# A change to a kernel

A Trainium2 kernel in raw Bass. Each change is traced through the code before it is run; then its result is given, and at the end why.

## The inputs

From the reference program:

~~~python
D_MODEL = 2048
BATCH = 1
SEQ = 512
DEPTH = 1
PLE_DIM = 256
ATT_HEADS = 16
ATT_HD = 64
ATT_W = ATT_HEADS * ATT_HD
ROT_DIM = ATT_HD // 4
ROPE_THETA = 500000.0
DILATION_CFG = ((128, 1), (512, 4), (2048, 16))
HG_HEADS = 8
HG_DK = 128
HG_DV = 128
HG_W = HG_HEADS * HG_DV
HG_F = HG_HEADS * HG_DK
HG_CHUNK = 64
MIX_W = ATT_W + HG_W
SPLITS = (ATT_W, ATT_W, ATT_W, ATT_W,
          HG_F, HG_F, HG_F, HG_W, HG_W)
IN_W = sum(SPLITS)
SPLIT_IDX = [int(i) for i in np.cumsum(SPLITS)[:-1]]
EPS = 1e-6
NEG = -1e30
DEPTH_2 = 2
HEAD_DIM = 128
RET_HEADS = 6
RET_W = RET_HEADS * HEAD_DIM
RET_CHUNK = 128
DIFF_HEADS = 4
DIFF_QK = HEAD_DIM // 2
DIFF_W = DIFF_HEADS * HEAD_DIM
Q_BLOCK = 128
LRU_W = 768
LRU_BLOCKS = 8
LRU_BW = LRU_W // LRU_BLOCKS
CONV_W = 4
LRU_C = 8.0
D_MIX = RET_W + DIFF_W + LRU_W
SPLIT_SIZES = (RET_W, RET_W, RET_W, RET_W,
               DIFF_W, DIFF_W, DIFF_W, DIFF_W,
               LRU_W, LRU_W)
D_IN = sum(SPLIT_SIZES)
def setup_inputs(seed=0):
    out = dict(first_inputs(seed))
    for name, value in second_inputs(seed + 1).items():
        if name != "x":
            out[name + "_2"] = value
    return out
def setup_inputs(seed=0):
    import zlib
    import numpy as np
    out = dict(_drawn_inputs(seed))
    spreads = {}
    factors = {'lb_fwd': 8.0,
     'lb_bwd': 8.0,
     'diff_lambda_k1_2': 2.853,
     'diff_subln_g_2': 3.597,
     'lru_ba_2': 64.0,
     'lru_bx_2': 63.673,
     'lru_conv_b_2': 3.939}
    for name, (base, spread) in spreads.items():
        noise = np.random.default_rng([zlib.crc32(name.encode()), seed]).standard_normal(out[name].shape)
        drawn = base * np.exp(spread * noise) if base else spread * noise
        out[name] = __import__('jax').numpy.asarray(drawn.astype(out[name].dtype))
    for name, factor in factors.items():
        out[name] = (out[name] * factor).astype(out[name].dtype)
    return out
~~~

## The kernel

This version passes the check below. Parts that the changes do not touch are left out, as marked.

~~~python
from contextlib import ExitStack
import numpy as np
import concourse.bass as bass
from concourse import mybir
F32 = mybir.dt.float32
F32R = mybir.dt.float32r
U8 = mybir.dt.uint8
I32 = mybir.dt.int32
ACT = mybir.ActivationFunctionType
ALU = mybir.AluOpType
AX = mybir.AxisListType
P = 128
S = 512
D = 2048
KT = D // P
EPS = 1e-6
NEG = -1e30
ROWS = 36
E_ROW = 16
X_ROW = 14
# ... lines 21 to 27 stand in the diff
HG_HEADS = 8
PAIRS = 8
LAYERS = 2
RET_HEADS, DIF_HEADS, LRU_TILES = 6, 4, 6
LRU_BW = 96
T_PP, T_HGG, T_HG, T_ATT, T_OUT, T_PG, T_L2 = 0, 2, 10, 42, 74, 90, 106
# ... lines 34 to 37 left out
G2_PRE, G2_POST, G2_SUB, CONV_W, CONV_B, BA, BX, LAM = 0, 16, 32, 33, 57, 63, 69, 75
PAR2 = 81
C_INV, C_EPS, C_LAM = 0, 3, 4
CST = 8
LRU_PAIRS = [(a, b) for b in range(LRU_TILES) for a in range(LRU_TILES)
# ... lines 43 to 49 stand in the diff
                 values={4: 0, 7: 1, 11: 2, 15: 3}, turn_late={0: 3}, values_late={0: 2, 2: 3}, last=2, out=3, v_copy=2)
class Tile:
    def __init__(self, c, *terms):
        self.c, self.terms = c, terms
    def plus(self, n):
        return Tile(self.c + n, *self.terms)
    def times(self, k, add=0):
        v = self.c * k + add
        for m, i in self.terms:
            v = i * (m * k) + v
        return v
    def pair(self):
        v = self.c // 2
        for m, i in self.terms:
            v = i * (m // 2) + v
        return v
    @property
    def odd(self):
        return self.c % 2
def build(nc, wt, xT, pT, pos1, pos2, par1, par2, dlam, gw, cst, idn, masks, bias, dec, cmask, out):
    ctx = ExitStack()
    with ctx:
        sems = {}
        def sb(name, shape, dt=F32):
            return ctx.enter_context(nc.sbuf_tensor(name, shape, dt))
        def sem(name):
            if name not in sems:
                sems[name] = ctx.enter_context(nc.semaphore(name))
            return sems[name]
# ... lines 79 to 85 left out
        MIX = sb("mixed", [P, KT, S])
        W = sb("work", [P, ROWS, S])
# ... lines 88 to 90 left out
        MSK = sb("level_masks", [P, 8, P], U8)
        ONES = sb("ones", [P, P])
        IDN = sb("identity", [P, P])
# ... lines 94 to 98 left out
        SM = sb("small", [P, 64])
        PRIME = sb("prime", [1, len(REUSE_SIGNALS) + 1])
        Z = [ctx.enter_context(nc.psum_tensor(f"z{i}", [P, S], F32)) for i in range(2)]
        SC = [ctx.enter_context(nc.psum_tensor(f"scores{i}", [P, S], F32)) for i in range(2)]
        TP = [ctx.enter_context(nc.psum_tensor(f"turned{i}", [P, S], F32)) for i in range(2)]
        OB = ctx.enter_context(nc.psum_tensor("o_bank", [P, S], F32))
        VB = ctx.enter_context(nc.psum_tensor("v_bank", [P, S], F32))
        def row(r, n=1):
            return W[:, r, :] if n == 1 else W[:, r:r + n, :]
        def view(r, off, dims):
            a = W[:]
            return bass.AP(a.tensor, r * S + off, [a.ap[0]] + dims)
        H = 0
        E = E_ROW
# ... lines 113 to 119 stand in the diff
        CTR, STR, CTD, STD, CM, DEC = 29, 30, 31, 32, 33, 34
        NRO = 8
        RA = [0, S, 2 * S - P, 3 * S - 3 * P]
        LTB, LR, LI, LA = 3, 5, 6, 7
        GW, XC = 9, 16
        SPARE = {2: SC[0], 3: SC[1]}
        PG_BANK = {2: SC[0], 3: SC[1]}
        LX_BANK = {2: SC[0], 3: SC[1], 4: TP[0], 5: TP[1]}
# ... lines 128 to 133 left out
        FIRST = {1: [Z[0], Z[1]], 2: [Z[0], VB]}
# ... lines 135 to 137 left out
        def _(sp):
            def load(t):
                sp.dma_start(RAW[:, t.odd, :], wt[t.times(1)]).then_inc(sem("w_raw1" if t.odd else "w_raw0"), 16)
# ... lines 141 to 197 left out
        def _(pe):
            def quarter(t, q, gen=None, spare=None, behind=2):
                bank = Z[t.odd] if spare is None else spare
# ... lines 201 to 204 left out
                        pe.wait_ge(sem("z_free"), t.times(1, 1 - T_HGG - behind))
                pe.wait_ge(sem("l_ready"), t.times(4, q + 1))
                for k in range(4 * q, 4 * q + 4):
                    if gen is not None:
                        pe.wait_ge(sem("u_ready"), gen * 16 + k + 1)
                    for n, (w, u) in enumerate(((WH, UH), (WH, UL), (WL, UH))):
                        mm = pe.matmul(bank[:], w[:, k, :], u[:, k, :], start=(k == 0 and n == 0),
                                       stop=(k == KT - 1 and n == 2))
                mm.then_inc(sem("w_free"), 1)
            def three_tiles(t, gen):
                pe.wait_ge(sem("z_free"), t.times(1, -T_HGG))
                for q in range(4):
                    pe.wait_ge(sem("l_ready"), t.times(4, 8 + q + 1))
                    for k in range(4 * q, 4 * q + 4):
# ... lines 219 to 222 left out
                        for x, bank in enumerate((Z[0], Z[1], SC[0])):
                            for n, (w, u) in enumerate(((hi, UH), (hi, UL), (lo, UH))):
                                mm = pe.matmul(bank[:], w[x], u[:, k, :], start=(k == 0 and n == 0),
                                               stop=(k == KT - 1 and n == 2))
                    mm.then_inc(sem("w_free"), 3)
            def pair_step(t, k, gen, block=1):
                q = k // 4
                if k == 0:
                    pe.wait_ge(sem("z_free"), t.times(1, -T_HGG if block == 1 else -T_HGG - 1))
# ... lines 232 to 237 left out
                for x in range(2):
                    for n, (w, u) in enumerate(((hi, UH), (hi, UL), (lo, UH))):
                        mm = pe.matmul(FIRST[block][x][:], w[x], u[:, k, :], start=(k == 0 and n == 0),
                                       stop=(k == KT - 1 and n == 2))
                if k % 4 == 3:
                    mm.then_inc(sem("w_free"), 2)
# ... lines 244 to 246 left out
            def third_tiles(t):
                for s in range(2):
                    for q in range(4):
                        quarter(t.plus(2 + s), q, spare=None if s else OUT_BANK)
            def sum_rows(src, bank, wait, done):
                pe.wait_ge(*wait)
                pe.matmul(bank[:], ONES[:], src, start=True, stop=True).then_inc(sem(done), 1)
            def sum_rows_last(n):
                pe.wait_ge(sem("sq_used"), PRIMED + n + 15)
                pe.matmul(OB[:], ONES[:], row(ACC), start=True, stop=False)
                pe.wait_ge(sem("sq_ready"), n + 16)
                pe.matmul(OB[:], ONES[:], row(SQ1), start=False, stop=True).then_inc(sem("sq_used"), 1)
            def turn_v(src, wait, done, bank=TP[0]):
                pe.wait_ge(*wait)
# ... lines 261 to 308 stand in the diff
                    mm.then_inc(sem("hav_done"), 1)
                if p == 14:
                    sum_rows(row(HSQ), TP[1], (sem("hsq_ready"), j + 1), "hss_done")
            def att_scores(j, a):
                for hd in range(2):
                    u = 2 * a + hd
                    pe.wait_ge(sem("sm_done"), PRIMED + j * 8 + max(u - 1, 0))
                    o = 64 * hd
                    pe.matmul(SC[hd][:], row(QT)[o:o + 64, a * P:(a + 1) * P], row(KTR)[o:o + 64, :],
                              start=True, stop=True).then_inc(sem("s_done"), 1)
            def att_values(j, a, bank=OB):
                if a == 0:
                    pe.wait_ge(sem("vn_ready"), j + 1)
                    if bank is OB:
                        pe.wait_ge(sem("att_done"), PRIMED + j)
                for hd in range(2):
                    pe.wait_ge(sem(f"pte{hd}"), PRIMED + j * 4 + a + 1)
                for c in range(4):
                    for hd in range(2):
                        mm = pe.matmul(bank[64 * hd:64 * hd + 64, a * P:(a + 1) * P],
                                       row(VN)[:, c * P + 64 * hd:c * P + 64 * hd + 64],
                                       row(PT + hd)[:, c * P:(c + 1) * P], start=(c == 0), stop=(c == 3))
                mm.then_inc(sem("av_done"), 1)
            def att_turn(j, a):
                for hd in range(2):
                    pe.wait_ge(sem("p_ready"), j * 8 + 2 * a + hd + 1)
                    pe.wait_ge(sem(f"pte{hd}"), PRIMED + j * 4 + a)
                    for c in range(4):
                        mm = pe.transpose(TP[hd][:, c * P:(c + 1) * P], row(PRB + hd)[:, c * P:(c + 1) * P], IDN[:])
                    mm.then_inc(sem("pt_done"), 1)
# ... lines 339 to 353 left out
            def ret_work(j, p, b):
# ... lines 355 to 363 left out
                if p == 6:
# ... lines 365 to 367 left out
                    for c in range(4):
                        mm = pe.matmul(OB[:, c * P:S], row(VN)[:, c * P:(c + 1) * P], view(0, RA[c], [[1, S - c * P]]),
# ... lines 370 to 373 left out
                if p == 9:
                    pe.wait_ge(sem("ra_ready"), PRIMED + j * 4 + 4)
                    for g in range(2):
                        use = [n for n, (x, y) in enumerate(LRU_PAIRS) if y == b]
                        for n in use:
                            mm = pe.matmul(SC[g][:], view(GW, (g * NG + n) * P, [[1, P]]), row(XC + LRU_PAIRS[n][0]),
# ... lines 380 to 388 left out
            def dif_values(j, a):
# ... lines 390 to 393 left out
                for c in range(a + 1):
                    mm = pe.matmul(OB[:, a * P:(a + 1) * P], row(VN)[:, c * P:(c + 1) * P],
                                   row(PT)[:, c * P:(c + 1) * P], start=(c == 0), stop=(c == a))
                mm.then_inc(sem("dav_done"), 1)
            def dif_turn(j, a):
                pe.wait_ge(sem("dp_ready"), j * 4 + a + 1)
                pe.wait_ge(sem("dpte"), PRIMED + j * 4 + a)
                for c in range(a + 1):
                    mm = pe.transpose(TP[0][:, c * P:(c + 1) * P], row(PRB)[:, c * P:(c + 1) * P], IDN[:])
# ... lines 403 to 422 left out
            def step(t, work=None, j=None, between={}, behind=(2, 2, 2, 2), **kw):
                for p in range(16):
                    s, q = divmod(p, 4)
                    if t is not None:
                        quarter(t.plus(s), q, behind=behind[s])
                    if work is not None:
                        WORK[work](j, p, **kw)
                    if p in between:
                        between[p]()
# ... lines 432 to 515 left out
        def _(act):
            def high(t, q, taken=None):
                n = t.plus(1)
                act.wait_ge(sem("w_raw1" if n.odd else "w_raw0"), n.pair() * 16 + 16)
                act.wait_ge(sem("w_free"), t.times(4, q + 1) if taken is None else taken)
# ... lines 521 to 528 left out
            def copy(dst, src, done=None, **kw):
                i = act.activation(dst, src, ACT.Copy, **kw)
                if done:
                    i.then_inc(sem(done), 1)
            def inv_root(bank, dst, width, wait, done, out=None):
                act.wait_ge(*wait)
# ... lines 535 to 572 stand in the diff
                if p == 14:
                    act.wait_ge(sem("hg_done"), PRIMED + j)
                    inv_root(TP[1], row(HRO), P, (sem("hss_done"), j + 1), "hro_ready")
            def att_turned(j, a):
                act.wait_ge(sem("pt_done"), PRIMED + j * 8 + 2 * a + 1)
                act.wait_ge(sem("av_done"), PRIMED + j * 4 + a)
                copy(row(PT), TP[0][:], "pte0")
            def att_work(j, p, late=None, at=GROUPED):
                if p in at["softmax"]:
                    a = at["softmax"][p]
                    for hd in range(2):
                        u = 2 * a + hd
                        act.wait_ge(sem("sm_done"), PRIMED + j * 8 + u + 1)
                        act.wait_ge(sem("pt_done"), PRIMED + j * 8 + max(u - 1, 0))
# ... lines 587 to 590 left out
                if p == at["v_copy"]:
                    act.wait_ge(sem("av_done"), PRIMED + j * 4)
# ... lines 593 to 596 left out
            def ret_work(j, p, load=None, b=None, cl=None):
                if p == 9:
                    if cl is not None:
                        act.wait_ge(sem("cl_ready"), cl)
                    for g in range(2):
                        act.wait_ge(sem("gate_done"), j * 2 + g + 1)
                        act.wait_ge(sem("scan_done"), PRIMED + j)
                        act.activation(row(LR + g), SC[g][:], ACT.Exp, bias=SM[:, 32 + 6 * g + b:33 + 6 * g + b],
                                       scale=-1.0).then_inc(sem("gate_read"), 1)
# ... lines 606 to 636 left out
            def dif_root(j):
                inv_root(TP[1], row(NRO), P, (sem("dss_done"), j + 1), "dro_ready")
            def dif_work(j, p, late=None):
                at = GROUPED
                if p in at["softmax"]:
                    a = at["softmax"][p]
                    w = (a + 1) * P
                    for hd in range(2):
# ... lines 645 to 647 left out
                        act.activation(row(PRB + hd)[:, 0:w], row(SMR + hd)[:, 0:w], ACT.Exp, bias=SM[:, hd:hd + 1],
                                       scale=-1.0, accum_out=SM[:, 2 + hd:3 + hd]).then_inc(sem("dexp_done"), 1)
# ... lines 650 to 653 left out
                if p == at["v_copy"]:
                    act.wait_ge(sem("dav_done"), PRIMED + j * 4)
                    act.wait_ge(sem("dv_turned"), j + 1)
                    copy(row(VN), VB[:], "dvn_ready")
                if p in at["turn"]:
                    dif_turned(j, at["turn"][p])
# ... lines 660 to 666 stand in the diff
                        for n in range(4 if q == 0 else 0):
                            high_apart(t.plus(4), n, 0, XV)
                    elif t is not None:
# ... lines 670 to 679 stand in the diff
                        gate_sigmoid(gates + s)
            def operand(t, src, scale=None, new=None, late=None, weights=True, done=None, taken=None):
                act.wait_ge(sem("w_free"), t.times(4))
                for q, (a, b) in enumerate(((0, 8), (8, 12), (12, 14), (14, 16))):
                    if late is not None and a == 14:
                        act.wait_ge(*late)
                    with act.Fori(a, b) as m:
                        if new is not None:
                            act.wait_ge(sem("h_new"), m + 1 + new)
                        if scale is None:
                            act.activation(UH[:, m, :], src[:, m, :], ACT.Copy).then_inc(sem("uh_ready"), 1)
                        else:
                            act.activation(UH[:, m, :], src[:, m, :], ACT.Copy,
                                           scale=scale[:, bass.ds(m, 1)]).then_inc(sem("uh_ready"), 1)
# ... lines 694 to 705 left out
            def out_slots(t, n, gain, root, loads=(), last="next", pair=False):
                def one(tt, m, s, used, first=False, quarters=4, taken=None, bank=None):
# ... lines 708 to 712 left out
                    bank = Z[s] if bank is None else bank
# ... lines 714 to 790 left out
            def sines(n):
                act.wait_ge(sem("angle_ready"), n * 2)
                for r in (COS, SIN):
                    act.activation(row(r), row(r), ACT.Sin).then_inc(sem("table_ready"), 1)
                act.preload_act_table_set("natural_log_exp_and_others")
                act.wait_ge(sem("table_ready"), n * 2)
                act.dma_start(tabs[n * 2 - 2:n * 2].rearrange("n p t -> p n t"), row(COS, 2)).then_inc(sem("tables_out"), 16)
# ... lines 798 to 801 left out
            gate_exps(3, 4)
            next_weights(5)
            gate_exps(5)
            next_weights(6)
            sines(1)
# ... lines 807 to 819 stand in the diff
                step(Tile(T_ATT, (4, i)), gate=i + 8, work="att", j=i - 1, late=i - 2)
            def operand_quarter(q):
                high(Tile(T_OUT), q, 4 * T_OUT + q - 3)
                if q == 2:
                    act.wait_ge(sem("att_done"), PRIMED + 4)
                if q == 3:
                    act.wait_ge(sem("att_done"), PRIMED + PAIRS - 2)
                for m in range(4 * q, min(4 * q + 4, 14)):
                    copy(UH[:, m, :], MIX[:, m, :], "uh_ready")
            def late_tile():
                act.wait_ge(sem("att_done"), PRIMED + PAIRS - 1)
# ... lines 831 to 833 left out
            step(Tile(T_OUT - 4), gate=PAIRS + 7, work="att", j=PAIRS - 2, late=PAIRS - 3, apart=True,
                 between={p: lambda q=q: operand_quarter(q) for p, q in ((13, 0), (14, 1), (15, 2))})
            step(None, work="att", j=PAIRS - 1, late=PAIRS - 2, at=LAST_PAIR, between={0: lambda: operand_quarter(3), 6: late_tile,
                 **{p: lambda q=q: next_output(q) for p, q in ((5, 0), (9, 1), (13, 2))}})
            act.wait_ge(sem("att_done"), PRIMED + PAIRS)
            copy(UH[:, 15, :], MIX[:, 15, :], "uh_ready")
            def layer_params(l):
                for n in range(2):
                    act.wait_ge(sem("lam_dot"), l + 1)
                    act.activation(SM[:, 10 + n:11 + n], SM[:, 8 + n:9 + n], ACT.Exp).then_inc(sem("lam_exp"), 1)
                act.wait_ge(sem("lam_abs"), l + 1)
                act.activation(SM[:, 18:24], SM[:, 12:18], ACT.Exp, scale=-1.0).then_inc(sem("lam_e"), 1)
# ... lines 846 to 854 left out
                act.activation(row(SQ0 + s), (Z[s] if bank is None else bank)[:], ACT.Exp, scale=-1.0).then_inc(sem("z_free"), 1)
# ... lines 856 to 969 left out
        def _(v):
            def wait_apart(name, value):
                value = value if isinstance(value, int) else v.to_reg(value)
                v.wait_ge(sem("ones_set"), 1)
                v.wait_ge(sem(name), value)
# ... lines 975 to 977 left out
                v.tensor_tensor(dst, (Z[t.odd] if bank is None else bank)[:], row(RSTD), ALU.mult).then_inc(sem("z_free"), 1)
            def sigmoid_of(r):
                v.tensor_scalar(row(r), row(r), 1.0, None, ALU.add)
                v.drain()
                v.reciprocal(row(r), row(r))
                v.drain()
            def bounded():
                v.drain()
                v.tensor_scalar(row(TM), row(RW), GATE_MIN, None, ALU.max).then_inc(sem("g_bounded"), 1)
            def gate_tile(t, n, dst, bank=None):
                rstd_mul(t, row(RW), bank)
                bounded()
                v.wait_ge(sem("gexp"), n + 1)
                v.tensor_tensor(dst, row(RW), row(TM), ALU.mult)
                v.drain()
            def rotated(t, dst, cos, sin, half, scale):
                z = Z[t.odd]
                v.drain()
                v.wait_ge(sem("w_free"), t.times(4, 4))
                v.scalar_tensor_tensor(out=row(dst), in0=z[:], scalar=scale, in1=row(cos), op0=ALU.mult, op1=ALU.mult)
                for o in range(0, P, half):
                    first = (o // half) % 2 == 0
                    x = o + half if first else o - half
                    i = v.scalar_tensor_tensor(out=row(TM)[o:o + half], in0=z[x:x + half, :], scalar=-scale if first else scale,
                                               in1=row(sin)[o:o + half], op0=ALU.mult, op1=ALU.mult)
                i.then_inc(sem("z_free"), 1)
                v.drain()
                v.tensor_tensor(row(dst), row(dst), row(TM), ALU.add)
            def take_heads(done):
                v.drain()
                v.tensor_copy(row(QT), row(QN))
                v.tensor_copy(row(KTR), row(KN)).then_inc(sem(done), 1)
# ... lines 1010 to 1051 stand in the diff
                    v.drain()
                    dst = MIX[:, j, :]
                    v.scalar_tensor_tensor(out=dst, in0=row(HTMP), scalar=PR1[:, G_HG:G_HG + 1], in1=dst,
                                           op0=ALU.mult, op1=ALU.mult).then_inc(sem("hg_done"), 1)
            def att_turned(j, a):
                v.wait_ge(sem("pt_done"), PRIMED + j * 8 + 2 * a + 2)
                v.wait_ge(sem("av_done"), PRIMED + j * 4 + a)
                v.tensor_copy(row(PT + 1), TP[1][:]).then_inc(sem("pte1"), 1)
            def att_out(j, bank=OB):
                v.wait_ge(sem("av_done"), PRIMED + j * 4 + 4)
                v.tensor_tensor(MIX[:, j + 8, :], bank[:], MIX[:, j + 8, :], ALU.mult).then_inc(sem("att_done"), 1)
            def att_work(j, p, late=None, at=GROUPED):
                if p in at["scores"]:
                    a = at["scores"][p]
                    for hd in range(2):
                        u = 2 * a + hd
                        wait_apart("s_done", j * 8 + u + 1)
                        v.tensor_tensor_reduce(row(SMR + hd), SC[hd][:], row(BIAS + a), -1.0, 3.0e38, ALU.add, ALU.min,
                                               SM[:, hd:hd + 1]).then_inc(sem("sm_done"), 1)
# ... lines 1071 to 1135 left out
            def dif_work(j, p, m=None, late=None):
                at = GROUPED
                if p in at["scores"]:
                    a = at["scores"][p]
                    w = (a + 1) * P
                    for hd in range(2):
                        wait_apart("ds_done", j * 8 + 2 * a + hd + 1)
                        v.tensor_tensor_reduce(row(SMR + hd)[:, 0:w], SC[hd][:, 0:w], row(CM)[:, S - w:S], -1.0, 3.0e38,
                                               ALU.add, ALU.min, SM[:, hd:hd + 1]).then_inc(sem("dsm_done"), 1)
                if p in at["softmax"]:
# ... lines 1146 to 1153 left out
                    v.scalar_tensor_tensor(out=row(PRB)[:, 0:w], in0=row(PRB + 1)[:, 0:w], scalar=SM[:, 6:7],
                                           in1=row(PRB)[:, 0:w], op0=ALU.mult, op1=ALU.add).then_inc(sem("dp_ready"), 1)
                if late is not None and p == at["out"]:
                    dif_out(late, m - 1)
            WORK = {"hg": hg_work, "att": att_work, "ret": ret_work, "dif": dif_work}
            def step(t, rot=None, scales=None, gate=None, hg=None, work=None, j=None, lru=None, take=None, fin=None, open_gate=False, between={}, **kw):
                for p in range(16):
                    s, q = divmod(p, 4)
                    if rot is not None:
                        if p in (3, 7):
                            rotated(t.plus(s), QN if p == 3 else KN, *rot, scales[s])
                        if p == 11:
                            rstd_mul(t.plus(2), row(VTA))
# ... lines 1167 to 1172 stand in the diff
                        lru_gate(t.plus(s), lru + s, s)
                    if work is not None:
                        v.drain()
                        WORK[work](j, p, **kw)
                    if p in between:
# ... lines 1178 to 1184 stand in the diff
                            d = 0 if p == 4 else 2
                            v.tensor_scalar(row(FF if p == 4 else FB), row(SE), LB[:, d + 1, :][:, hg_col(hg)],
                                            LB[:, d, :][:, hg_col(hg)], ALU.mult, ALU.add)
                    if hg is not None and p == 14:
                        hg_prepare(j if work == "hg" else None)
                    if take is not None and p == 13:
                        take_heads(take)
                    if fin is not None and p == 1:
                        v.wait_ge(sem("gexp"), fin + 1)
                        v.tensor_tensor(MIX[:, fin, :], row(RW), row(TM), ALU.mult)
                        v.drain()
                    if gate is not None and p == 15:
                        if open_gate:
                            rstd_mul(t.plus(3), row(RW))
                            bounded()
                        else:
                            gate_tile(t.plus(3), gate[0], MIX[:, gate[1], :])
            def hg_col(i):
                return bass.ds(i, 1)
            def lru_gate(t, n, b):
                gate_tile(t, n, row(RW))
                v.tensor_tensor(MIX[:, 10 + b, :], MIX[:, 10 + b, :], row(RW), ALU.mult).then_inc(sem("lru_done"), 1)
# ... lines 1207 to 1307 left out
            def angles(n):
# ... lines 1309 to 1314 left out
                ang, nn, rr, mm = (row(ANG + r) for r in range(4))
# ... lines 1316 to 1324 left out
                v.scalar_tensor_tensor(out=rr, in0=nn, scalar=-c2, in1=rr, op0=ALU.mult, op1=ALU.add)
                v.drain()
                v.scalar_tensor_tensor(out=rr, in0=nn, scalar=-c3, in1=rr, op0=ALU.mult, op1=ALU.add)
                v.drain()
                v.tensor_scalar(mm, rr, TWO_PI / 4, -TWO_PI, ALU.is_gt, ALU.mult)
                v.drain()
                v.scalar_tensor_tensor(out=mm, in0=rr, scalar=TWO_PI / 4, in1=mm, op0=ALU.add, op1=ALU.add)
                v.drain()
                v.wait_ge(sem("tables_out"), n * 16)
                v.tensor_scalar(dst_c, mm, PI, -PI, ALU.min, ALU.max).then_inc(sem("angle_ready"), 1)
# ... lines 1335 to 1340 stand in the diff
                                ALU.subtract).then_inc(sem("p_split"), 1)
            v.wait_ge(sem("cs_loaded"), 32)
            v.tensor_tensor(SM[:, 0:8], PR1[:, LBF + 8:LBF + 16], PR1[:, LBF:LBF + 8], ALU.subtract)
            v.tensor_tensor(SM[:, 8:16], PR1[:, LBB + 8:LBB + 16], PR1[:, LBB:LBB + 8], ALU.subtract).then_inc(sem("lb_diff"), 1)
            v.drain()
            low(0, W[:, H:H + 16, :], PR1[:, G_PRE:G_PRE + 16], 0, 12)
            v.wait_ge(sem("e_out"), 16)
            low(0, W[:, H:H + 16, :], PR1[:, G_PRE:G_PRE + 16], 12, 16)
            v.wait_ge(sem("masks_loaded"), 16)
            v.tensor_copy(MSK[:].rearrange("p n t -> p (n t)"), MIX[:, 6:8, :].rearrange("p a b -> p (a b)"))
# ... lines 1351 to 1389 left out
            step(None, work="att", j=PAIRS - 1, late=PAIRS - 2, at=LAST_PAIR, fin=15,
                 between={0: lambda: low_quarter(0), 1: lambda: low_quarter(1), 2: lambda: low_quarter(2),
# ... lines 1392 to 1398 left out
                v.wait_ge(sem("z_free"), cnt)
# ... lines 1400 to 1424 left out
            for l in range(LAYERS):
# ... lines 1426 to 1443 left out
                step(Tile(T_L2 + R_RET, (PER_LAYER, l)), rot=(CTR, STR, 64), scales=scr, take="rqt_ready", gate=(gl, 0),
                     between={p: lambda m=m: lru_conv(m, l) for p, m in ((0, 2), (4, 3), (7, 4), (9, 5))})
# ... lines 1446 to 1448 left out
                step(Tile(T_L2 + R_DIF, (PER_LAYER, l)), rot=(CTD, STD, 32), scales=scd, take="dqt_ready",
                     gate=(gl + 6, 6), work="ret", j=l * RET_HEADS + RET_HEADS - 1, m=5)
# ... lines 1451 to 1465 left out
                v.wait_ge(sem("gexp"), gl + 16)
# ... lines 1467 to 1478 left out
            for m in range(POOL_LAST, KT, 2):
# ... lines 1480 to 1482 left out
                for o in range(2):
                    v.tensor_tensor(W[:, m + o, :], W[:, m + o, :], LAST[m + o - POOL_LAST][:],
                                    ALU.add).then_inc(sem("h_last"), 1)
# ... lines 1486 to 1490 left out
def constants():
# ... lines 1492 to 1497 left out
            cst[p, 0] = inv1[p % 32]
        cst[p, 1] = invr[p % 64]
        cst[p, 2] = invd[p % 32]
    cst[:, C_EPS] = EPS
    for l in range(LAYERS):
# ... lines 1503 to 1511 stand in the diff
    count = np.zeros((S, S))
    for w, dil in ((128, 1), (512, 4), (2048, 16)):
        half = (w // 2) // dil
        count += (d % dil == 0) & (np.abs(d) // dil <= half)
    bias = np.where(count > 0, np.log(np.maximum(count, 1)), NEG).astype(np.float32)
    bias = np.ascontiguousarray(bias.reshape(4, P, S).transpose(1, 0, 2))
# ... lines 1518 to 1524 left out
def layout(i):
# ... lines 1526 to 1528 left out
    aq, ak, av, ag, hq, ff, fb, hv, hg = (range(8 * n, 8 * n + 8) for n in range(9))
# ... lines 1530 to 1573 left out
~~~

## The check

Each version is built for the chip and then run in the instruction-level simulator with its race detector on. The run must end, and the outputs must be finite and agree with the reference within bounds. A version can fail by a data race, a semaphore race, a deadlock, NaN or inf, wrong values, a read of memory that it has not written, or a refusal by the build. The simulator fills memory that was never written with NaN and refuses most reads of bytes that still belong to an earlier tile. The race detector takes semaphore waits and drains, with what follows from them, as order. Queue order serves between TensorE's matmuls and transposes, except in the row-tile case below; on another engine it does not order a compute instruction's write after an earlier compute instruction's read, whatever the distance. It also counts as data races, when nothing orders them, two engines on one PSUM bank and 32-partition quadrant, reads included; two matmuls from different row tiles of one tiling mode into one bank and quadrant; and two Pool instructions in which different Q7 cores both read or both write the same 16 partitions, the cores being counted from each operand's start partition. A wait on an engine's compute instruction covers its earlier compute instructions. Most reads of SBUF or PSUM bytes last written under another tensor's name are refused, padding included.

## Change 1, to the kernel above

~~~diff
--- before.py
+++ after.py
@@ -21,7 +21,7 @@
 PRIMED = 1
 POOL_LAST = 10
 GATE_MIN = -42.0
-REUSE_SIGNALS = ("hav_done", "hg_done", "lv_free", "hro_ready", "att_done", "pte0", "pte1", "sm_done", "pt_done", "av_done",
+REUSE_SIGNALS = ("hav_done", "hg_done", "x8_free", "cmp_free", "dia_free", "hro_ready", "att_done", "pte0", "pte1", "sm_done", "pt_done", "av_done",
                  "ra_ready", "ret_done", "dpte", "dsm_done", "dif_done", "dpt_done", "dav_done", "rav_done", "scan_done",
                  "gate_read", "sq_used")
 ATT_W, ATT_HD = 1024, 64
@@ -43,7 +43,7 @@
              if any(max(LRU_BW * n, P * a) < min(LRU_BW * (n + 1), P * (a + 1)) and
                     max(LRU_BW * n, P * b) < min(LRU_BW * (n + 1), P * (b + 1)) for n in range(8))]
 NG = len(LRU_PAIRS)
-LEVEL_AT = {1: 0, 2: 1, 3: 2, 4: 3, 6: 4, 7: 5, 8: 6, 10: 7, 11: 8, 12: 9}
+ROUNDS = 5
 GROUPED = dict(scores={0: 0, 4: 1, 8: 2, 12: 3}, softmax={1: 0, 5: 1, 9: 2, 13: 3}, turn={4: 0, 8: 1, 12: 2},
                values={8: 0, 12: 1}, turn_late={0: 3}, values_late={0: 2, 4: 3}, last=4, sums=5, out=5, v_copy=4)
 LAST_PAIR = dict(scores={0: 0, 2: 1, 6: 2, 10: 3}, softmax={1: 0, 4: 1, 8: 2, 12: 3}, turn={3: 0, 6: 1, 10: 2, 14: 3},
@@ -113,7 +113,10 @@
         SQ0, SQ1, ACC, RSTD = 32, 33, 34, 35
         ANG, COS, SIN = 8, 12, 13
         FB, FF, Q, VT, QB, KF, QF, KB, TT, HVN, AT = 0, 1, 2, 3, 4, 5, 6, 7, 8, 10, 11
-        HSQ, HRO, HTMP, KM, KS, SG, SE = 15, 16, 17, 18, 19, 20, 21
+        HSQ, HRO, HTMP, KS, SG, SE = 15, 16, 17, 19, 20, 21
+        AC = HTMP
+        KM = {1: 22, 2: 18, 3: 26, 4: 22, 5: 18}
+        QM = {1: 23, 2: 24, 3: 27, 4: 23, 5: 24}
         QT, KTR, VTA, QN, KN, RW, TM = 22, 23, 24, 25, 26, 27, 28
         CT1, ST1, BIAS = 29, 30, 31
         SMR, PRB, VN, PT = 0, 2, 4, 5
@@ -261,48 +264,65 @@
                 for c in range(4):
                     mm = pe.transpose(bank[:, c * P:(c + 1) * P], src[:, c * P:(c + 1) * P], IDN[:])
                 mm.then_inc(sem(done), 1)
+            def small_level(j, n, bank, slot):
+                if n == 0:
+                    pe.wait_ge(sem("qk_ready"), j * 5 + 1)
+                else:
+                    pe.wait_ge(sem("cf_ready"), j * ROUNDS + n)
+                    pe.wait_ge(sem("cb_ready"), j * ROUNDS + n)
+                for x in range(0, S, 32):
+                    o, at = x % P, slot * P + x // P * 32
+                    kk = row(KM[n] if n else KS)[:, x:x + 32]
+                    qq = row(QM[n] if n else Q)[:, x:x + 32]
+                    mm = pe.matmul(bank[o:o + 32, at:at + 32], kk, qq, start=True, stop=True)
+                return mm
+            def half_level(j, n):
+                pe.wait_ge(sem("qk_ready"), j * 5 + n - 4)
+                h = 1 << (n - 1)
+                for x in range(0, S, 2 * h):
+                    o = x % P
+                    pe.matmul(VB[o:o + h, x + h:x + 2 * h], row(KF)[:, x:x + h], row(QF)[:, x + h:x + 2 * h],
+                              start=True, stop=True)
+                    mm = pe.matmul(VB[o + h:o + 2 * h, x:x + h], row(KB)[:, x + h:x + 2 * h], row(QB)[:, x:x + h],
+                                   start=True, stop=True)
+                return mm
             def hg_work(j, p):
-                def level(n):
-                    pe.wait_ge(sem("qk_ready"), j * 9 + max(n, 1))
-                    if 1 <= n <= 7:
-                        pe.wait_ge(sem("km_ready"), j * 7 + n)
-                    if n < 2:
-                        pe.wait_ge(sem("lv_free"), PRIMED + j * 10)
-                    elif n < 9:
-                        pe.wait_ge(sem("lv_free"), PRIMED + j * 10 + n - 1)
-                    if n <= 8:
-                        bank = SC[n % 2]
-                        g = max(32, 1 << n) if n < 8 else P
-                        for x in range(0, S, g):
-                            o, keys = x % P, slice(x, x + g)
-                            queries = keys
-                            if n == 0:
-                                kk, qq = row(KS)[:, keys], row(Q)[:, queries]
-                            elif n < 8:
-                                h = 1 << (n - 1)
-                                kk = row(KM)[:, keys]
-                                qq = view(QB, x, [[2 * h, g // (2 * h)], [2 * S + h, 2], [1, h]])
-                            else:
-                                c = x // P
-                                kk = row(KB if c % 2 else KF)[:, keys]
-                                c ^= 1
-                                qq = row(QF if c % 2 else QB)[:, c * P:(c + 1) * P]
-                            mm = pe.matmul(bank[o:o + g, keys], kk, qq, start=True, stop=True)
-                    else:
-                        pe.wait_ge(sem("hvn_ready"), j + 1)
-                        pe.wait_ge(sem("hro_ready"), PRIMED + j)
-                        for c in range(4):
-                            bank = TP[c // 2]
-                            kk = row(KF if c < 2 else KB)[:, c * P:(c + 1) * P]
-                            qq = row(QF)[:, 256:512] if c < 2 else row(QB)[:, 0:256]
-                            mm = pe.matmul(bank[:, (c % 2) * 256:(c % 2) * 256 + 256], kk, qq, start=True, stop=True)
-                    mm.then_inc(sem("lv_done"), 1)
                 if p == 1:
                     turn_v(row(VT), (sem("z_free"), j * 4 + (T_HG + 4 - T_HGG)), "hv_turned")
-                if p in LEVEL_AT:
-                    level(LEVEL_AT[p])
+                    pe.wait_ge(sem("x8_free"), PRIMED + j)
+                    for n in range(3):
+                        mm = small_level(j, n, SC[0], n)
+                    mm.then_inc(sem("lv_done"), 1)
+                if p == 5:
+                    pe.wait_ge(sem("cmp_free"), PRIMED + j * 2)
+                    for n in range(3, 6):
+                        small_level(j, n, SC[1], n - 3)
+                    pe.wait_ge(sem("dia_free"), PRIMED + j)
+                    half_level(j, 6).then_inc(sem("lv_done"), 1)
+                if p == 7:
+                    half_level(j, 7).then_inc(sem("lv_done"), 1)
+                if p == 9:
+                    pe.wait_ge(sem("qk_ready"), j * 5 + 4)
+                    pe.wait_ge(sem("cmp_free"), PRIMED + j * 2 + 1)
+                    for c in range(4):
+                        kk = row(KB if c % 2 else KF)[:, c * P:(c + 1) * P]
+                        d = c ^ 1
+                        qq = row(QF if d % 2 else QB)[:, d * P:(d + 1) * P]
+                        mm = pe.matmul(SC[0][:, c * P:(c + 1) * P], kk, qq, start=True, stop=True)
+                    mm.then_inc(sem("lv_done"), 1)
+                if p == 11:
+                    pe.wait_ge(sem("qk_ready"), j * 5 + 5)
+                    pe.wait_ge(sem("hvn_ready"), j + 1)
+                    pe.wait_ge(sem("hro_ready"), PRIMED + j)
+                    for c in range(4):
+                        bank = TP[c // 2]
+                        kk = row(KF if c < 2 else KB)[:, c * P:(c + 1) * P]
+                        qq = row(QF)[:, 256:512] if c < 2 else row(QB)[:, 0:256]
+                        mm = pe.matmul(bank[:, (c % 2) * 256:(c % 2) * 256 + 256], kk, qq, start=True, stop=True)
+                    mm.then_inc(sem("lv_done"), 1)
                 if p == 13:
-                    pe.wait_ge(sem("lv_free"), PRIMED + j * 10 + 10)
+                    pe.wait_ge(sem("at_ready"), j + 1)
+                    pe.wait_ge(sem("x9_free"), j + 1)
                     pe.wait_ge(sem("hg_done"), PRIMED + j)
                     for c in range(4):
                         mm = pe.matmul(OB[:], row(HVN)[:, c * P:(c + 1) * P], row(AT + c), start=(c == 0), stop=(c == 3))
@@ -535,38 +555,45 @@
                 act.activation(dst, bank[:], ACT.Ln, bias=CS[:, C_EPS:C_EPS + 1], scale=1.0 / width)
                 act.drain()
                 act.activation(dst if out is None else out, dst, ACT.Exp, scale=-0.5).then_inc(sem(done), 1)
-            def gate_exp(t, src=RW, dst=TM, done="gexp"):
-                act.wait_ge(sem("z_free"), t.times(1, -T_HGG + 1))
-                act.activation(row(dst), row(src), ACT.Exp, scale=-1.0).then_inc(sem(done), 1)
+            def sigmoid(r, done):
+                act.activation(row(r), row(r), ACT.Exp, scale=-1.0)
+                act.drain()
+                act.activation(row(r), row(r), ACT.Ln, bias=ONES[:, 0:1])
+                act.drain()
+                act.activation(row(r), row(r), ACT.Exp, scale=-1.0).then_inc(sem(done), 1)
             def gate_sigmoid(n):
                 act.wait_ge(sem("g_bounded"), n + 1)
-                act.activation(row(TM), row(TM), ACT.Exp, scale=-1.0)
-                act.drain()
-                act.activation(row(TM), row(TM), ACT.Ln, bias=ONES[:, 0:1])
-                act.drain()
-                act.activation(row(TM), row(TM), ACT.Exp, scale=-1.0).then_inc(sem("gexp"), 1)
+                sigmoid(TM, "gexp")
+            def hg_copies(j, n):
+                h = 1 << (n - 1)
+                nb = S // (2 * h)
+                over = (KM[n] - QM[n]) * S
+                act.wait_ge(sem("hf_ready"), j * ROUNDS + n)
+                if n >= 4:
+                    act.wait_ge(sem("lv_done"), j * 5 + 1)
+                copy(view(QM[n], h, [[over - h, 2], [2 * h, nb], [1, h]]),
+                     view(QF, h, [[-(S + h), 2], [2 * h, nb], [1, h]]), "cf_ready")
+                act.wait_ge(sem("hb_ready"), j * ROUNDS + n)
+                copy(view(QM[n], 0, [[over + h, 2], [2 * h, nb], [1, h]]),
+                     view(QB, 0, [[3 * S + h, 2], [2 * h, nb], [1, h]]), "cb_ready")
             def hg_work(j, p):
+                if p <= 3:
+                    hg_copies(j, p + 2)
                 if p == 1:
                     act.wait_ge(sem("hav_done"), PRIMED + j)
                     act.wait_ge(sem("hv_turned"), j + 1)
                     copy(row(HVN), TP[0][:], "hvn_ready")
-                    act.wait_ge(sem("lv_done"), j * 10 + 1)
-                    copy(view(AT, 0, [[S + P, 4], [1, P]]), SC[0][:].rearrange("p (c t) -> p c t", c=4), "lv_free")
-                n = LEVEL_AT.get(p, -1) + 1
-                if 1 <= n <= 7:
-                    h = 1 << (n - 1)
-                    act.wait_ge(sem("qk_ready"), j * 9 + n)
-                    copy(view(KM, 0, [[2 * h, S // (2 * h)], [h, 2], [1, h]]),
-                         view(KF, 0, [[2 * h, S // (2 * h)], [2 * S + h, 2], [1, h]]), "km_ready")
-                if n == 9:
-                    act.wait_ge(sem("lv_done"), j * 10 + 9)
-                    act.wait_ge(sem("lv_free"), PRIMED + j * 10 + 8)
+                if p == 7:
+                    act.wait_ge(sem("lv_done"), j * 5 + 3)
+                    copy(view(AT, 0, [[S + P, 4], [1, P]]), VB[:].rearrange("p (c t) -> p c t", c=4), "dia_free")
+                if p == 9:
+                    act.wait_ge(sem("lv_done"), j * 5 + 4)
                     copy(view(AT, P, [[2 * S + 2 * P, 2], [S - P, 2], [1, P]]),
-                         SC[0][:].rearrange("p (a b t) -> p a b t", a=2, b=2), "lv_free")
-                if n == 10:
-                    act.wait_ge(sem("lv_done"), j * 10 + 10)
+                         SC[0][:].rearrange("p (a b t) -> p a b t", a=2, b=2), "x8_free")
+                if p == 11:
+                    act.wait_ge(sem("lv_done"), j * 5 + 5)
                     copy(view(AT, 256, [[S, 2], [1, 256]]), TP[0][:].rearrange("p (a t) -> p a t", a=2))
-                    copy(view(AT + 2, 0, [[S, 2], [1, 256]]), TP[1][:].rearrange("p (a t) -> p a t", a=2), "lv_free")
+                    copy(view(AT + 2, 0, [[S, 2], [1, 256]]), TP[1][:].rearrange("p (a t) -> p a t", a=2), "x9_free")
                 if p == 13:
                     act.wait_ge(sem("hav_done"), PRIMED + j + 1)
                     act.activation(row(HSQ), OB[:], ACT.Square).then_inc(sem("hsq_ready"), 1)
@@ -660,7 +687,7 @@
                 if late is not None and p == at["sums"]:
                     dif_root(late)
             WORK = {"hg": hg_work, "att": att_work, "ret": ret_work, "dif": dif_work}
-            def step(t, gate=None, gates=None, hg=False, work=None, j=None, apart=False, between={}, **kw):
+            def step(t, gate=None, gates=None, hg=None, work=None, j=None, apart=False, between={}, **kw):
                 for p in range(16):
                     s, q = divmod(p, 4)
                     if t is not None and apart and s == 3:
@@ -670,10 +697,13 @@
                         high(t.plus(s), q)
                     if p in between:
                         between[p]()
-                    if hg and p in (3, 7, 11):
-                        gate_exp(t.plus(s), SG, SE, "sg_exp")
                     if work is not None:
                         WORK[work](j, p, **kw)
+                    if hg is not None and p in (3, 7, 11):
+                        act.wait_ge(sem("sg_bounded"), hg * 3 + p // 4 + 1)
+                        sigmoid(SE, "sg_exp")
+                    if hg is not None and p == 15:
+                        hg_copies(hg, 1)
                     if gate is not None and p == 15:
                         gate_sigmoid(gate)
                     if gates is not None and q == 3:
@@ -807,13 +837,13 @@
             gate_exps(6)
             next_weights(7)
             gate_exps(7)
-            step(Tile(T_HG), hg=True, between={7: lambda: sines(2), 11: lambda: sines(3)})
+            step(Tile(T_HG), hg=0, between={7: lambda: sines(2), 11: lambda: sines(3)})
             act.wait_ge(sem("tables_out"), 64)
             act.dma_start(row(CT1), tabs[0]).then_inc(sem("tab1_loaded"), 16)
             act.dma_start(row(ST1), tabs[1]).then_inc(sem("tab1_loaded"), 16)
             act.dma_start(W[:, BIAS:BIAS + 4, :], bias).then_inc(sem("tab1_loaded"), 16)
             with act.Fori(1, HG_HEADS) as i:
-                step(Tile(T_HG, (4, i)), hg=True, work="hg", j=i - 1)
+                step(Tile(T_HG, (4, i)), hg=i, work="hg", j=i - 1)
             step(Tile(T_ATT), gate=8, work="hg", j=HG_HEADS - 1)
             step(Tile(T_ATT + 4), gate=9, work="att", j=0)
             with act.Fori(2, PAIRS - 1) as i:
@@ -1010,42 +1040,72 @@
             def hg_prepare(j):
                 v.drain()
                 if j is not None:
-                    v.wait_ge(sem("lv_done"), j * 10 + 10)
+                    v.wait_ge(sem("lv_done"), j * 5 + 5)
                 v.tensor_scalar(row(KF), row(FF), -1.0, 1.0, ALU.mult, ALU.add)
                 v.tensor_scalar(row(KB), row(FB), -1.0, 1.0, ALU.mult, ALU.add)
                 v.tensor_tensor(view(QB, 0, [[2 * S, 2], [1, S]]), view(FB, 0, [[S, 2], [1, S]]),
-                                view(Q, 0, [[0, 2], [1, S]]), ALU.mult)
+                                view(Q, 0, [[0, 2], [1, S]]), ALU.mult).then_inc(sem("hf_ready"), 1)
+                v.drain()
+                v.tensor_tensor(row(KS), row(KF), row(KB), ALU.add).then_inc(sem("hb_ready"), 1)
                 v.tensor_tensor(view(TT, 0, [[S, 2], [1, 256]]), view(FB, 0, [[S, 2], [2, 256]]),
-                                view(FB, 1, [[S, 2], [2, 256]]), ALU.mult)
-                v.drain()
-                v.tensor_tensor(row(KS), row(KF), row(KB), ALU.add).then_inc(sem("qk_ready"), 1)
+                                view(FB, 1, [[S, 2], [2, 256]]), ALU.mult).then_inc(sem("qk_ready"), 1)
+            def products(j, n):
+                h = 1 << (n - 1)
+                nb = S // (2 * h)
+                starts = [0, 256, 384, 448, 480, 496, 504, 508]
+                tr, to = (FB, 0) if n == 1 else (TT, starts[n - 2])
+                if n <= ROUNDS:
+                    v.wait_ge(sem("cf_ready"), j * ROUNDS + n)
+                else:
+                    v.wait_ge(sem("lv_done"), j * 5 + n - 4)
+                x = view(QF, h, [[-(S + h), 2], [2 * h, nb], [1, h]])
+                y = view(tr + 1, to, [[1, 2], [2, nb], [0, h]])
+                i = v.tensor_tensor(x, x, y, ALU.mult)
+                if n < ROUNDS:
+                    i.then_inc(sem("hf_ready"), 1)
+                if n <= ROUNDS:
+                    v.wait_ge(sem("cb_ready"), j * ROUNDS + n)
+                x = view(QB, 0, [[3 * S + h, 2], [2 * h, nb], [1, h]])
+                y = view(tr, to + 1, [[-1, 2], [2, nb], [0, h]])
+                v.tensor_tensor(x, x, y, ALU.mult).then_inc(sem("hb_ready" if n < ROUNDS else "qk_ready"), 1)
+                if 2 <= n <= 7:
+                    to2 = starts[n - 1]
+                    v.tensor_tensor(view(TT, to2, [[S, 2], [1, nb]]), view(TT, to, [[S, 2], [2, nb]]),
+                                    view(TT, to + 1, [[S, 2], [2, nb]]), ALU.mult)
+                v.drain()
+            def merge(bank, levels):
+                for slot, n in enumerate(levels):
+                    src = bank[:, slot * P:(slot + 1) * P]
+                    if n == 0:
+                        i = v.tensor_copy(row(AC)[:, 0:P], src)
+                    else:
+                        i = v.copy_predicated(row(AC)[:, 0:P], MSK[:, n, :], src)
+                    if slot == 2:
+                        i.then_inc(sem("cmp_free"), 1)
+                    v.drain()
             def hg_work(j, p):
-                n = LEVEL_AT.get(p, 0)
-                if 1 <= n <= 8:
-                    h = 1 << (n - 1)
-                    nb = S // (2 * h)
-                    v.wait_ge(sem("lv_done"), j * 10 + n + 1)
-                    tr, to = (FB, 0) if n == 1 else (TT, [0, 256, 384, 448, 480, 496, 504, 508][n - 2])
-                    x = view(QF, h, [[-(S + h), 2], [2 * h, nb], [1, h]])
-                    y = view(tr + 1, to, [[1, 2], [2, nb], [0, h]])
-                    v.tensor_tensor(x, x, y, ALU.mult)
-                    x = view(QB, 0, [[3 * S + h, 2], [2 * h, nb], [1, h]])
-                    y = view(tr, to + 1, [[-1, 2], [2, nb], [0, h]])
-                    v.tensor_tensor(x, x, y, ALU.mult).then_inc(sem("qk_ready"), 1)
-                    if 2 <= n <= 7:
-                        to2 = [0, 256, 384, 448, 480, 496, 504, 508][n - 1]
-                        v.tensor_tensor(view(TT, to2, [[S, 2], [1, nb]]), view(TT, to, [[S, 2], [2, nb]]),
-                                        view(TT, to + 1, [[S, 2], [2, nb]]), ALU.mult)
-                    if n <= 7:
-                        if n == 1:
-                            wait_apart("lv_free", PRIMED + j * 10 + 1)
-                        m = MSK[:, n, :]
-                        mk = bass.AP(m.tensor, m.offset, [m.ap[0], [0, 4], [1, P]])
-                        v.copy_predicated(view(AT, 0, [[S + P, 4], [1, P]]), mk,
-                                          SC[n % 2][:].rearrange("p (c t) -> p c t", c=4)).then_inc(sem("lv_free"), 1)
-                        v.drain()
-                    else:
-                        v.drain()
+                if p <= 1:
+                    products(j, p + 1)
+                if p == 2:
+                    v.wait_ge(sem("lv_done"), j * 5 + 1)
+                    merge(SC[0], (0, 1, 2))
+                    products(j, 3)
+                    products(j, 4)
+                if p == 3:
+                    products(j, 5)
+                if p == 5:
+                    products(j, 6)
+                    merge(SC[1], (3, 4, 5))
+                if p == 7:
+                    products(j, 7)
+                if p == 9:
+                    products(j, 8)
+                    v.wait_ge(sem("dia_free"), PRIMED + j + 1)
+                    for g in range(4):
+                        a = W[32 * g:32 * g + 32]
+                        dst = bass.AP(a.tensor, a.offset + AT * S + 32 * g, [a.ap[0], [S + P, 4], [1, 32]])
+                        i = v.tensor_copy(dst, row(AC)[32 * g:32 * g + 32, 0:P].rearrange("p (c t) -> p c t", c=4))
+                    i.then_inc(sem("at_ready"), 1)
                 if p == 15:
                     v.wait_ge(sem("hro_ready"), PRIMED + j + 1)
                     v.tensor_tensor(row(HTMP), OB[:], row(HRO), ALU.mult)
@@ -1167,6 +1227,8 @@
                     if hg is not None:
                         if p in (3, 7, 11):
                             rstd_mul(t.plus(s), row(SG))
+                            v.drain()
+                            v.tensor_scalar(row(SE), row(SG), GATE_MIN, None, ALU.max).then_inc(sem("sg_bounded"), 1)
                         if p == 15:
                             rstd_mul(t.plus(3), row(VT))
                     if lru is not None and q == 3:
@@ -1178,7 +1240,6 @@
                         between[p]()
                     if hg is not None and p in (4, 8, 12):
                         v.wait_ge(sem("sg_exp"), hg * 3 + p // 4)
-                        sigmoid_of(SE)
                         if p == 12:
                             v.tensor_tensor(row(Q), row(SG), row(SE), ALU.mult)
                         else:
@@ -1335,6 +1396,7 @@
                 v.tensor_scalar(dst_s, rr, PI, -PI, ALU.min, ALU.max).then_inc(sem("angle_ready"), 1)
                 v.drain()
             v.memset(ONES[:], 1.0).then_inc(sem("ones_set"), 1)
+            v.memset(VB[:], 0.0)
             for k in range(2):
                 v.wait_ge(sem("ph_ready"), k + 1)
                 v.tensor_tensor(PL[:, k, :], MIX[:, 14 + k, :], PH[:, k, :].bitcast(F32),
@@ -1503,9 +1565,9 @@
         li = 0.8 - 0.6 * np.exp(-0.3 * l)
         cst[:, C_LAM + 2 * l], cst[:, C_LAM + 2 * l + 1] = li, 1.0 - li
     a = np.arange(P)
-    x = a[:, None] ^ a[None, :]
+    x = (a[:, None] % 32) ^ (a[None, :] % 32)
     masks = np.zeros((P, 8, P), np.float32)
-    for n in range(1, 8):
+    for n in range(1, 6):
         masks[:, n, :] = (x >= 1 << (n - 1)) & (x < 1 << n)
     t = np.arange(S)
     d = t[:, None] - t[None, :]
~~~

### Trace

1. Hunks in order.
- `REUSE_SIGNALS`: `lv_free` out; `x8_free`, `cmp_free`, `dia_free` in, primed to 1.
- `LEVEL_AT` replaced by `ROUNDS = 5`.
- Rows: `AC` = 17 (same as `HTMP`); `KM` 22/18/26/22/18; `QM` 23/24/27/23/24. Rows 22 to 27 are also `QT, KTR, VTA, QN, KN, RW`.
- TensorE: `small_level` (32x32 tiles into `SC[0]`, `SC[1]`), `half_level` (into `VB`), level 8 into `SC[0]` at p=9, level 9 into `TP` at p=11; `lv_done` is now 5 per head.
- ScalarE: `sigmoid`, `hg_copies` (`cf_ready`, `cb_ready`), copies `VB` to the `AT` diagonal, `SC[0]`, `TP`.
- ScalarE `step`: `sg_bounded` wait, `sigmoid(SE)`, `hg_copies(hg, 1)` at p=15; callers pass `hg=0`, `hg=i`.
- VectorE: `hg_prepare`, `products`, `merge`, `AC` to `AT` copies; `SE` bound; `sigmoid_of(SE)` removed; `v.memset(VB[:], 0.0)`.
- Masks: indices mod 32, levels 1 to 5.

2. Counts per head. `hf_ready`: 1 from `hg_prepare`, 1 each from products 1 to 4, total 5; `hb_ready` likewise. `cf_ready`, `cb_ready`: `hg_copies` n=1 (previous step, p=15) and n=2..5 (p=0..3), total 5. `qk_ready`: prepare, products 5, 6, 7, 8, total 5. `half_level(j, 6)` waits j*5+2 (products 5), level 7 j*5+3, p=9 j*5+4, p=11 j*5+5. `lv_done`: p=1, 5, 7, 9, 11; products 6, 7, 8 wait j*5+2, +3, +4. For j=7 the last waits are 40. All agree.

3. Deadlock between engines? TensorE p=1 needs `cf_ready` j*5+2: ScalarE p=0 `hg_copies(j, 2)` needs products 1 at VectorE p=0, which needs `hg_copies(hg, 1)` of the step before. ScalarE p=2 (n=4) needs products 3, at VectorE p=2 after `lv_done` j*5+1 from TensorE p=1; TensorE's quarter p=2 needs only `high` at p=2, issued before `hg_work`. TensorE p=5 needs n=5, copied at ScalarE p=3. At VectorE p=3 `rstd_mul` precedes `products(j, 5)` and needs quarter 3, whose `high` ScalarE issues after `hg_copies(j, 4)`; that needs only VectorE p=2. No cycle appears.

4. Reuse of rows 22/23 (n=1 and n=4): `if n >= 4: act.wait_ge(sem("lv_done"), j * 5 + 1)` covers the p=1 matmuls that read levels 1 and 2. For n=1..3 of head j+1, `hf_ready` follows `hg_prepare`'s wait `lv_done` j*5+5, so the reads of levels 3 to 5 are finished.

5. Last head, step `T_ATT`: VectorE `rotated` writes `KN` (26) at p=7, while TensorE reads `KM[3]` = 26 at p=5. It waits `w_free` for tile s=1, incremented by quarter p=7, after the p=5 matmuls. `QN` = 25 is not in `KM` or `QM`. `VTA` (24) at p=11, `QT`/`KTR` at p=13 and `RW` (27) at p=15 come after `products(j, 8)`'s wait `lv_done` j*5+4. Closed.

6. In-place products against ScalarE reads. `products` waits `cf_ready` before rewriting `QF`/`KF` parts, `cb_ready` before `QB`/`KB` parts. The `cf` copy reads QF upper halves and KF lower halves; in the previous round `hf_ready` follows the writer of those rows. For n=1, `hf_ready` sits on the `QB`/`QF` instruction, which covers the earlier `KF`, `KB` writes. `KS` reads `KF`, `KB` and products 1 then writes them on the same engine: `cf_ready` j*5+1 follows only `hf_ready`, which precedes the `KS` instruction. VectorE `step` issues `v.drain()` before `WORK[work]`, which orders that read before the write. The `TT` write by prepare is drained the same way.

7. PSUM row tiles in `small_level`. A matmul at x has operands `row(...)[:, x:x+32]` on all 128 partitions, so the row tile is the same; only the output partition o varies. These are column tiles, with no row-tile conflict. `half_level` is the same with h=32 and 64; outputs start at 0, 32, 64, 96. All use `start=True, stop=True`, and nothing accumulates.

8. `SC[0]`: TensorE p=1 waits `x8_free` 1+j, after ScalarE's p=9 read of head j-1. VectorE merge at p=2 waits `lv_done` j*5+1. TensorE p=9 waits `cmp_free` 1+2j+1, given by that merge. ScalarE p=9 waits j*5+4. `SC[1]`: TensorE p=5 waits `cmp_free` 1+2j, the `SC[1]` merge of head j-1. The merge at VectorE p=5 follows `products(j, 6)`'s wait j*5+2. Each slot's 128 columns are fully written on all four quadrants. For j=0 the earlier use of `SC[0]` as a spare bank is in lines left out; `qk_ready` 1 comes a full step later.

9. A wait that different increments can meet? `cmp_free` has one source. `hf_ready`, `hb_ready`, `qk_ready` are VectorE only; `cf_ready`, `cb_ready`, `dia_free`, `x8_free` ScalarE only. The primed increments are in lines left out and are driven by `REUSE_SIGNALS`.

10. `VB`. ScalarE p=7 reads the whole bank. Per 128-column block, level 6 writes partitions 0:32 x 32:64, 32:64 x 0:32, 64:96 x 96:128, 96:128 x 64:96; level 7 the two off-diagonal 64 blocks. The four diagonal 32 blocks are only written by `v.memset(VB[:], 0.0)`, which makes the read defined, and VectorE overwrites them in `AT` at p=9. The memset is fp32, legal for PSUM, and long ordered before TensorE through `qk_ready`.

11. Does TensorE level 7 collide with the ScalarE read? ScalarE waits j*5+3, the end of level 7. The next head's level 6 waits `dia_free` 1+(j+1). In step `T_ATT`, `turn_v` for attention j=0 comes a step later; its bank and wait are left out, but it follows TensorE p=13's `at_ready`, which follows `dia_free`.

12. `AT` writes against the previous head's p=13 matmuls. ScalarE waits `hav_done` 1+j at p=1. VectorE's p=9 copies wait `dia_free` 1+j+1, which follows it and orders them after ScalarE's diagonal write. TensorE p=13 waits `at_ready` and `x9_free`; the latter covers ScalarE's p=9 copy. `hand-built dst` takes `a.offset` for partition 32g with source on the same partitions; columns (c*(S+P) + 32g) match `at = slot*P + c*32`.

13. `AC` = `HTMP`: head j-1's p=15 read of `HTMP` is followed by drains before the p=2 merge; the p=9 read of `AC` is drained before p=15. `merge` drains between levels.

14. `TP[0]`: ScalarE's p=11 read of head j-1 against `turn_v` at p=1: TensorE p=13 waited `x9_free`. `TP[1]` at p=14 likewise.

15. `SE`. VectorE writes it at p=3, 7, 11 after a drain, so its p=4 and p=8 reads are ordered; ScalarE's last write is covered by the `sg_exp` wait. exp(42) is finite, and exp(-ln(1+e^-x)) is the sigmoid. `ONES` as bias follows through `sg_bounded`.

16. Masks. For partition p, column c*32+t, the mask tests (p%32)^t, giving levels 1 to 5; level 0 stays on the diagonal. `KM[n]` takes KF in lower halves and KB in upper; `QM[n]` takes QB lower, QF upper, as the old views did. For n=2, `over` = -6S, a step of -3074, fits 16 bits.

17. Forecast. Every new access traced is ordered and counts agree. The riskiest is the whole-bank read of `VB` at ScalarE p=7, closed by `v.memset(VB[:], 0.0)` and `act.wait_ge(sem("lv_done"), j * 5 + 3)`. A residual risk lies in rows 22 to 27 during the first heads, where left-out lines decide. A pass is expected.

Verdict before the run: it passes the check (chance of passing: 66 in 100).

### Result

The version passed the check.

## Why change 1 passed

A near version read memory that it had not written, or went out of bounds:

~~~text
RuntimeError: Attempt to read data for psum tensor v_bank (id: 8) accessed memory that's partially uninitialized
~~~

From that version to this one:

~~~diff
--- before.py
+++ after.py
@@ -1397,4 +1397,5 @@
                 v.drain()
             v.memset(ONES[:], 1.0).then_inc(sem("ones_set"), 1)
+            v.memset(VB[:], 0.0)
             for k in range(2):
                 v.wait_ge(sem("ph_ready"), k + 1)
~~~

The weakest place is ScalarE's p=7 `copy(view(AT, 0, [[S + P, 4], [1, P]]), VB[:].rearrange(...), "dia_free")`, which reads all 128 x 512 elements of `VB`. In each 128-column block, `half_level(j, 6)` writes four 32x32 blocks and `half_level(j, 7)` two 64x64 blocks: 4096 + 8192 = 12288 of 16384. The four diagonal 32x32 blocks, 16 in the bank, get no `half_level` matmul.

`v.memset(VB[:], 0.0)` writes them first. A wait on a VectorE compute instruction covers its earlier compute instructions, so `qk_ready` orders the memset before `half_level`, and `lv_done` j*5+3 orders both before the copy. The Trainium skill, PSUM — Partial Sum Buffer, states that a first matmul clears written-bits, not data, so `start=True` leaves the zeros.

The deciding rule comes from the message: most reads of partly unwritten memory are refused, as this one of `v_bank` was. The near version lacks only the memset and stopped on `v_bank` as "partially uninitialized". The message names no instruction; the p=7 copy of head 0 is the likely reader.

VectorE's p=9 copies from `row(AC)` overwrite those blocks in `AT` before `at_ready`, so the zeros do not reach the p=13 matmuls. Behaviour on a chip: not run.

The trace in hindsight. Step 3 is false about `high`: `high(t, q)` takes `n = t.plus(1)` and waits `w_free` at `t.times(4, q + 1)`, which `quarter(t, q)` itself raises. So TensorE's quarter p=2 does not need the `high` at p=2, nor quarter 3 the one at p=3; each of those `high` calls waits for its quarter. Step 3's conclusion, no cycle, is borne out by the run. No other step is contradicted by the printed code. Step 10 decided it: it listed the blocks that levels 6 and 7 write in `VB`, found the diagonal blocks unwritten by them, and closed on the memset; the near version's message confirms that line. Its "only written by" holds up to the first read; `FIRST[2]` also names `VB`, and its callers are left out.

Among the steps resting on left-out lines or a guess: 3 (`quarter` waits on `l_ready`, whose producer is not printed), 5 (the VectorE and TensorE calls of step `T_ATT`), 8 (`SC[0]` at j=0), 9 (priming), 11 (attention's `turn_v`). The result settles these, and step 17's doubt about rows 22 to 27, for the simulator only.

To carry over. When a change fills a PSUM bank with sub-block matmuls and then copies the whole bank out, list the blocks written and find an earlier, ordered writer under that tensor's name for the rest, even if those values are overwritten afterwards.
